# A change to a kernel

A Trainium2 kernel in raw Bass. Each change is traced through the code before it is run; then its result is given, and at the end why.

## The inputs

From the reference program:

~~~python
D_MODEL = 1024
BATCH = 1
SEQ = 256
DEPTH = 2
CHUNK = 64
EPS = 1e-6
LRU_WIDTH = D_MODEL
LRU_BLOCKS = 16
LRU_BLOCK_DIM = LRU_WIDTH // LRU_BLOCKS
LRU_CONV = 4
LRU_C = 8.0
RET_QK_DIM = 256
RET_V_DIM = 512
RET_HEADS = D_MODEL // RET_QK_DIM
RET_QK = RET_HEADS * RET_QK_DIM
RET_V = RET_HEADS * RET_V_DIM
ROPE_BASE = 10000.0
SC_WIDTH = D_MODEL
SC_CONV = 3
D_FF = 2816
SPLIT_SIZES = (LRU_WIDTH, LRU_WIDTH, RET_QK, RET_QK, RET_V, RET_V,
               SC_WIDTH, SC_WIDTH, SC_WIDTH, 3 * D_MODEL)
MIX_IN = sum(SPLIT_SIZES)
DEPTH_2 = 1
HEAD_DIM = 64
N_HEADS_A = 8
N_KV_A = 2
GROUP_A = N_HEADS_A // N_KV_A
WINDOW_A = 128
N_HEADS_B = 8
DILATED_PATTERNS = ((128, 1), (512, 4), (2048, 16))
WIDTH_A = N_HEADS_A * HEAD_DIM
WIDTH_B = N_HEADS_B * HEAD_DIM
D_MIX = WIDTH_A + WIDTH_B
KV_WIDTH_A = N_KV_A * HEAD_DIM
D_IN_PROJ = WIDTH_A + 2 * KV_WIDTH_A + 3 * WIDTH_B
N_BIAS_HEADS = N_HEADS_A + N_HEADS_B
NUM_BUCKETS = 32
MAX_DISTANCE = 1024
D_FF_2 = 4 * D_MODEL
def setup_inputs(seed=0):
    out = dict(first_inputs(seed))
    for name, value in second_inputs(seed + 1).items():
        if name != "x":
            out[name + "_2"] = value
    return out
def setup_inputs(seed=0):
    import zlib
    import numpy as np
    out = dict(_drawn_inputs(seed))
    spreads = {}
    factors = {'lru_b_a': 8.0,
     'lru_b_x': 8.0,
     'ffn2_pre_g': 3.499,
     'ffn2_post_g': 4.916,
     'g_pre_mix_2': 3.913,
     'sink_a_2': 8.0,
     'g_out_a_2': 33.301,
     'g_out_b_2': 34.359,
     'g_post_mix_2': 17.157,
     'g_pre_mlp_2': 20.73,
     'g_post_mlp_2': 26.655,
     'b_ple_gate_2': 38.738,
     'g_post_ple_2': 36.418}
    for name, (base, spread) in spreads.items():
        noise = np.random.default_rng([zlib.crc32(name.encode()), seed]).standard_normal(out[name].shape)
        drawn = base * np.exp(spread * noise) if base else spread * noise
        out[name] = __import__('jax').numpy.asarray(drawn.astype(out[name].dtype))
    for name, factor in factors.items():
        out[name] = (out[name] * factor).astype(out[name].dtype)
    return out
~~~

## The kernel

This version passes the check below. Parts that the changes do not touch are left out, as marked.

~~~python
from contextlib import ExitStack
import numpy as np
import concourse.bass as bass
from concourse import mybir
F32 = mybir.dt.float32
F32R = mybir.dt.float32r
I32 = mybir.dt.int32
ALU = mybir.AluOpType
ACT = mybir.ActivationFunctionType
AX_X = mybir.AxisListType.X
ds = bass.ds
P = 128
S = 256
D = 1024
DEPTH = 2
# ... lines 16 to 21 left out
KD = D // P
# ... lines 23 to 45 left out
V_CW, V_CB, V_BA, V_BX, V_LAM, V_SW, NV = 0, 4, 5, 6, 7, 8, 11
NVEC = DEPTH * NV
B0 = DEPTH * SLOTS
# ... lines 49 to 63 left out
for _l in range(DEPTH):
# ... lines 65 to 75 left out
for _l in range(DEPTH):
# ... lines 77 to 111 left out
    def __init__(self, sem, per, primed=0):
        self.sem, self.per, self.primed = sem, per, primed
    def at(self, l, k):
        return l * self.per + (self.primed + k)
class Chain:
    def __init__(self, eng, sem):
        self.eng, self.sem, self.n = eng, sem, 0
    def done(self, ins):
        ins.then_inc(self.sem, 1)
        self.n += 1
        self.eng.wait_ge(self.sem, self.n)
# ... lines 123 to 146 left out
def build(nc, t, out, scratch):
    ctx = ExitStack()
    with ctx:
# ... lines 150 to 153 left out
        def signal(name, per, primed=0):
# ... lines 155 to 159 left out
        u = sb("u", [P, 2, KD, S], F32R)
# ... lines 161 to 163 left out
        with ExitStack() as shared:
            a0 = shared.enter_context(nc.sbuf_tensor("a0", [P, 8 * (S + 3)], F32))
# ... lines 166 to 168 left out
        a1, a2, a4, a5 = (sb(f"a{i}", [P, 2048]) for i in (1, 2, 4, 5))
        act2 = sb("act2", [P, 2, 512])
# ... lines 171 to 178 left out
        vec = sb("vec", [P, KD, NVEC])
        small = sb("small", [P, 64])
        inv_freq = sb("inv_freq", [P, 1])
        minus_half = sb("minus_half", [P, KD])
        sink = sb("sink", [P, 8])
        soft = sb("soft", [P, 5, KD])
        rates = sb("rates", [P, 2, KD])
        ps = ctx.enter_context(nc.psum_tensor("ps", [P, 8, 512], F32))
        def tiles(a):
            return a[:, 0:2048].rearrange("p (k n) -> p k n", n=S)
        def by_token(a):
            return a[:, 0:2048].rearrange("p (t n) -> p t n", t=TT)
        rows, bias_rows = a1[0:32, D:2 * D], a0[0:32, 0:D]
        angle = probs[:, :, :].rearrange("p a n -> p (a n)")[:, 0:2 * S].rearrange("p (r n) -> p r n", r=2)
        xa_pad = a0[:, :].rearrange("p (k n) -> p k n", n=S + 3)
        prod_pad = a0[:, 0:8 * (S + 2)].rearrange("p (k n) -> p k n", n=S + 2)
        ple = a0[:, 0:TT * D].rearrange("p (t n) -> p t n", t=TT)
        attn_rows, v_attn = by_token(a5), a0[:, 0:1280].rearrange("p (t n) -> p t n", t=TT)
# ... lines 197 to 203 stand in the diff
        onehot, allowed = bias_rows[0:32, 0:REL], bias_rows[0:NHEAD, 512:512 + REL]
        rel = bias_rows[0:NHEAD, 0:REL]
        table = small[0:32, 32:32 + NHEAD]
        attn_ss, attn_ms, attn_rs = small[:, 32:40], small[:, 40:44], small[:, 52:56]
        post_ss, post_ms, post_rs = small[:, 48:52], small[:, 12:14], small[:, 14:16]
        ret_ss, ret_ms, ret_rs = small[:, 16:18], small[:, 18:20], small[:, 20:22]
        def flat(a):
            return a.rearrange("p k n -> p (k n)")
        h_parts = [(flat(h_hi[:, 8 * i:8 * i + 8, :]), flat(h_lo[:, 8 * i:8 * i + 8, :])) for i in range(2)]
        def parts(n):
            if n in ASIDE:
                return h_parts[0 if ASIDE[n] == G_GATE else 1]
            if n in LENT:
# ... lines 217 to 226 left out
        def col_sum(j):
            return act2[:, j % 2, :].rearrange("p (a n) -> p a n", a=2)
# ... lines 229 to 267 left out
        lru_w_loaded = signal("lru_w_loaded", 4 * 16)
        xa_ready = signal("xa_ready", 4)
        xc_ready = signal("xc_ready", KD)
        lru_gates = signal("lru_gates", KD)
        lru_acts = signal("lru_acts", KD)
        gated_x = signal("gated_x", KD, 2)
# ... lines 274 to 304 left out
        vec_loaded = [sem(f"vec_loaded{i}") for i in range(2)]
# ... lines 306 to 329 left out
        for l in range(DEPTH):
            for which, base in ((0, l * SLOTS), (1, l * SLOTS + FFN2)):
                w_in, w_o = w_ffn_in[which], w_ffn_out[which]
                for p in range(FFN_PAIRS):
                    n = base + (2 * p if p < FIRST_PAIRS else FFN_IN2 + 2 * (p - FIRST_PAIRS))
                    for part in range(2):
                        c = p * SLOTC + part * D_FF
                        SOURCE[n + part] = w_in[:, l * KD:l * KD + KD, c:c + SLOTC]
# ... lines 338 to 342 left out
            for name, count in STAGES:
                for j in range(count):
                    n = l * SLOTS + AT[name] + j
                    if name in V_HALF:
                        c = MC["v"] + D * V_HALF[name]
                        src = w_mix_in[:, l * KD + 2 * j:l * KD + 2 * j + 2, c:c + D]
                    elif name in ROW_FORM:
                        per, ks = ROW_FORM[name], 4 * ROW_FORM[name]
                        w, c0, k0 = (w_mix_in, MC[name], KD * l) if name in MC else (w_out[name], 0, ks * l)
                        k, c = k0 + 4 * (j % per), c0 + 512 * (j // per)
                        src = w[:, k:k + 4, c:c + 512]
                    elif name in MC:
                        src = w_mix_in[:, l * KD:l * KD + KD, MC[name] + SLOTC * j:MC[name] + SLOTC * (j + 1)]
                    else:
                        src = w_out[name][:, l * KD + 2 * j:l * KD + 2 * j + 2, :]
# ... lines 358 to 363 left out
        for part in range(2):
# ... lines 365 to 372 left out
        def row_bank(g, q):
            return ps[:, q if g == G_UP else 4 + q, :]
        def turned(g, tt, half):
            return ps[:, 4 + 2 * tt + half, :]
        def third_rows(g, tt):
            return act2[:, 0 if g % 3 == 2 else 1, S * tt:S * tt + S]
        def plain_gate(l, which, p):
            return p == 0 or p == 1 and 3 * l + 2 * which in THREE_HEADS
        def band(h):
            return (a1 if h % BANDS < 5 else a2)[:, (h % 5) * BIASW:(h % 5 + 1) * BIASW]
        def attended(h, tt):
            return ps[:, 6 + h // 4 % 2, S * tt + 64 * (h % 4):S * tt + 64 * (h % 4) + 64]
        def wide_halves(bank):
            return [ps[:, bank:bank + 2, S * i:S * i + S] for i in range(2)]
# ... lines 387 to 399 stand in the diff
            return slice(512 * (q % 2), 512 * (q % 2) + 512)
        block = ctx.enter_context(nc.Block())
        @block.sync
        def _(sp):
            for tt in range(TT):
                sp.dma_start(x[:, tt, :], t["x"].rearrange("b (t p) d -> p (b t) d", p=P)[:, tt, :]).then_inc(x_loaded[tt], 16)
            for i, n in enumerate(ORDER):
                src = SOURCE[n]
                if i == 0:
                    for part, loaded in ((0, first_half_loaded), (1, raw_loaded[0])):
                        sp.dma_start(raw[0][:, 1024 * part:1024 * part + 1024].rearrange("p (k n) -> p k n", n=SLOTC),
                                     src[:, 4 * part:4 * part + 4, :]).then_inc(loaded, 16)
                    continue
                if i >= RAW:
# ... lines 414 to 422 left out
        def _(pool):
            own = Chain(pool, pool_own)
            def until(sig, count):
                pool.wait_ge(sig, count)
# ... lines 427 to 444 left out
                    until(x_ready.sem, x_ready.at(g, 4))
                pool.dma_start(gain_row[:, :], after).then_inc(gain_loaded.sem, 16)
                if before is not None:
                    until(pre_scaled.sem, pre_scaled.at(g, 4))
                    pool.dma_start(pre_gain[:, :], before).then_inc(pre_gain_loaded.sem, 16)
            def gain_of(name, l):
                return bcast(t[name][ds(l, 1), :], D)
            def band_source(h):
                return bass.AP(tensor=scratch.tensor, offset=scratch.offset + h * 512, ap=[[1, P], [1, BIASW]])
            nc.gpsimd.memset(minus_half[:, :], -0.5).then_inc(halves_ready, 1)
            pool.wait_ge(halves_ready, 1)
            own.done(nc.gpsimd.memset(ident[:, :], 0.0))
            nc.gpsimd.affine_select(out=ident[:, :], in_=ident[:, :], compare_op=ALU.not_equal, fill=1.0,
# ... lines 458 to 464 stand in the diff
            for l in range(DEPTH):
                gains(3 * l, gain_of("ffn1_post_g", l), gain_of("mix_pre_g", l))
                G = nc.gpsimd
                lam = of_layer(l)[:, :, V_LAM]
                lam3, z, w, w2, s = (soft[:, i, :] for i in range(5))
                until(vec_ready, 1)
                own.done(G.tensor_scalar(lam3, lam, -1.0, 0.0, ALU.mult, ALU.max))
                own.done(G.tensor_scalar(w, lam3, 2.0, None, ALU.mult))
                own.done(G.tensor_tensor(z, w, lam, ALU.add))
                pool.sem_inc(lam_ready.sem, 1)
                until(lam_exp.sem, lam_exp.at(l, 1))
                own.done(G.tensor_scalar(w, z, 2.0, None, ALU.add))
                own.done(G.tensor_tensor(w, w, w, ALU.mult))
                own.done(G.tensor_tensor(w, w, minus_half[:, :], ALU.pow))
                own.done(G.tensor_tensor(w, w, z, ALU.mult))
                own.done(G.tensor_tensor(w2, w, w, ALU.mult))
                own.done(G.tensor_scalar(s, w2, 1.0 / 17, None, ALU.mult))
                for odd in (15, 13, 11, 9, 7, 5, 3):
                    own.done(G.tensor_scalar(s, s, 1.0 / odd, None, ALU.add))
                    own.done(G.tensor_tensor(s, s, w2, ALU.mult))
                own.done(G.tensor_scalar(s, s, 1.0, 8.0, ALU.add, ALU.mult))
                own.done(G.tensor_tensor(s, s, w, ALU.mult))
                own.done(G.tensor_scalar(lam3, lam3, 4.0, None, ALU.mult))
                own.done(G.tensor_tensor(rates[:, 0, :], s, lam3, ALU.add))
# ... lines 489 to 499 stand in the diff
                for h in range(HEADS):
                    until(ret_sum.sem, ret_sum.at(l, h + 1))
                    own.done(nc.gpsimd.tensor_scalar(ret_ms, ret_ss, 1.0 / HV, EPS, ALU.mult, ALU.add))
                    nc.gpsimd.tensor_tensor(ret_rs, ret_ms, minus_half[:, 0:2], ALU.pow).then_inc(ret_scale.sem, 1)
                boundary(3 * l + 2, 1.0)
                gains(3 * l + 2, gain_of("ffn2_post_g", l),
                      gain_of("ffn1_pre_g", l + 1) if l + 1 < DEPTH else gain_of("g_pre_mix_2", 0))
                if l == DEPTH - 1:
                    until(slot_used, ENTRY[3 * l + 2] + 3)
                    pool.dma_start(table, t["rel_bias_table_2"]).then_inc(consts_loaded, 16)
                    pool.dma_start(onehot, t["onehot"]).then_inc(consts_loaded, 16)
                    pool.dma_start(allowed, t["allowed"]).then_inc(consts_loaded, 16)
                    pool.wait_ge(rel_stored, 16)
# ... lines 513 to 517 left out
            for h in range(BANDS, NHEAD):
                pool.wait_ge(b["logits"], h - 9)
                loaded = b["bias_loaded0" if h % 2 == 0 else "bias_loaded1"]
                pool.dma_start(band(h), band_source(h)).then_inc(loaded, 16)
                pool.wait_ge(loaded, 16 * ((h - BANDS) // 2 + 1))
# ... lines 523 to 525 left out
            for kind in range(2):
# ... lines 527 to 533 left out
                if kind == 0:
                    pool.wait_ge(b["logits"], NHEAD)
                    pool.dma_start(a1[:, 0:2 * S].rearrange("p (t n) -> p t n", t=TT),
# ... lines 537 to 541 left out
            pool.dma_start(a2[:, 0:D], gain_of("b_ple_gate_2", 0)).then_inc(b["brow_loaded"], 16)
# ... lines 543 to 549 left out
        def _(act):
            A = nc.scalar.activation
            own = Chain(act, act_own)
            def head(n, only=None):
# ... lines 554 to 558 left out
                for c in range(2):
                    if only is None or only == c:
                        part = slice(c * size(n) // 2, (c + 1) * size(n) // 2)
# ... lines 562 to 568 left out
            def post_square(g, q, by):
# ... lines 570 to 573 left out
                A(a5[:, 512 * q:512 * q + 512], row_bank(g, q), ACT.Square, scale=D ** -0.5 / by,
                  accum_out=post_ss[:, q:q + 1]).then_inc(post_sum.sem, 1)
            def pre_squares(g, tt):
                for q in (2 * tt, 2 * tt + 1):
# ... lines 578 to 581 left out
                    A(a5[:, 512 * q:512 * q + 512], x[:, tt, halves(q)], ACT.Square, scale=D ** -0.5,
# ... lines 583 to 640 left out
            def silu(l, which, base, p):
# ... lines 642 to 645 left out
                if plain_gate(l, which, p):
                    A(act2[:, pair % 2, :], ps[:, 4 + 2 * p, :], ACT.Silu).then_inc(act_ready.sem, 1)
                else:
                    A(act2[:, pair % 2, :].rearrange("p (a n) -> p a n", a=2), wide_halves(0)[1], ACT.Copy)\
                     .then_inc(gate_low.sem, 1)
            def silu_of_sum(l, which, p):
                pair = FFN_PAIRS * which + p
                act.wait_ge(gate_summed.sem, gate_summed.at(l, pair + 1))
                A(act2[:, pair % 2, :], act2[:, pair % 2, :], ACT.Silu).then_inc(act_ready.sem, 1)
# ... lines 655 to 660 left out
            def feed_forward(l, which, base):
                for p in range(FFN_PAIRS):
# ... lines 663 to 675 left out
                    if which == 1 and l == DEPTH - 1 and p == 5:
# ... lines 677 to 696 left out
            def gelu(l, j):
                pair = slice(2 * j, 2 * j + 2)
                act.wait_ge(col_summed.sem, col_summed.at(l, col_index("ya", j) + 1))
                A(tiles(a2)[:, pair, :], tiles(a2)[:, pair, :], ACT.Gelu_apprx_tanh).then_inc(gelu_ready.sem, 1)
            def mixer(l):
                lv = of_layer(l)
                for name, count in STAGES:
                    for j in range(count):
                        n = l * SLOTS + AT[name] + j
                        m = AT[name] + j - MIX0
                        bank = (2 + j) % 4
                        pair = slice(2 * j, 2 * j + 2)
                        pv = ps[:, bank, :].rearrange("p (a n) -> p a n", a=2)
                        c = m - GATE0
                        if 0 <= c < KD:
                            act.wait_ge(lru_gates.sem, lru_gates.at(l, c + 1))
                            act.wait_ge(gated_x.sem, gated_x.at(l, c - 1))
# ... lines 714 to 723 stand in the diff
                            h = (m - 35) // 2
                            act.wait_ge(ret_turned.sem, ret_turned.at(l, h + 1))
                            for i in range(2):
                                A(h_hi[:, 4 * h + 2 * i:4 * h + 2 * i + 2, :], ret_bank(i).rearrange("p (k n) -> p k n", n=S),
                                  ACT.Copy).then_inc(ret_head.sem, 1)
                        if (name, j) in (("sc_out", 3), ("mix_out", 1)):
                            mix_heads(l, 0 if name == "sc_out" else 1)
                        if name == "g" and j % 2 == 1:
                            h = j // 2
                            act.wait_ge(ret_out.sem, ret_out.at(l, h + 1))
                            if h >= 1:
                                act.wait_ge(ret_scale.sem, ret_scale.at(l, h))
                            for tt in range(TT):
                                own.done(A(act2[:, 1, :], ps[:, 5 + tt, :], ACT.Square, accum_out=ret_ss[:, tt:tt + 1]))
# ... lines 738 to 751 left out
                        elif name == "ya":
                            A(tiles(a2)[:, pair, :], col_halves(j)[1], ACT.Copy).then_inc(col_low.sem, 1)
# ... lines 754 to 757 left out
                        elif name == "ga" and j % 2 == 1:
                            act.wait_ge(oa_ready.sem, oa_ready.at(l, 4))
                            for tt in range(TT):
                                A(columns_of(a5, j // 2, tt), half_bank(j // 2, tt), ACT.Sigmoid).then_inc(ga_ready.sem, 1)
                        elif name == "g" and j % 2 == 1:
# ... lines 763 to 765 left out
                            for tt in range(TT):
                                A(columns_of(a2, h % 2, tt), half_bank(h % 2, tt), ACT.Silu).then_inc(g_ready.sem, 1)
                        elif name == "sc":
                            A(tiles(a1)[:, pair, :], col_halves(j)[1], ACT.Copy).then_inc(col_low.sem, 1)
# ... lines 770 to 774 left out
                        elif name == "gb" and j % 2 == 1:
                            for tt in range(TT):
                                A(columns_of(a4, j // 2, tt), half_bank(j // 2, tt), ACT.Sigmoid).then_inc(gb_ready.sem, 1)
                        elif name == "gc" and j % 2 == 1:
                            for tt in range(TT):
                                act.wait_ge(ret_added.sem, ret_added.at(l, j + tt))
                                A(columns_of(a4, j // 2, tt), half_bank(j // 2, tt), ACT.Sigmoid).then_inc(gc_ready.sem, 1)
                        early(n)
                        if m == GATE0 + KD - 1:
                            act.wait_ge(lru_acts.sem, lru_acts.at(l, KD))
                            for k in range(KD):
                                ins = A(tiles(a5)[:, k, :], tiles(a5)[:, k, :], ACT.Exp, scale=rates[:, 1, k:k + 1])
                            ins.then_inc(decays_ready.sem, 1)
                        if m == GATE0 + KD + 1:
# ... lines 789 to 795 stand in the diff
               .then_inc(pos_loaded, 16)
            act.wait_ge(first_half_loaded, 16)
            head(0, 0)
            u_heads(0, 0)
            act.wait_ge(raw_loaded[0], 16)
            head(0, 1)
            u_heads(0, 1)
            head(1)
            head(2)
            head_copy(0, 0)
            head(3)
            head_copy(0, 1)
            head(4)
            for l in range(DEPTH):
# ... lines 810 to 852 left out
            for s in range(NHEAD):
# ... lines 854 to 861 left out
                for tt in range(TT):
                    c = 4 * (s % 2) + tt
                    A(act2[:, s % 2, S * tt:S * tt + S], act2[:, s % 2, S * tt:S * tt + S], ACT.Exp,
                      bias=small[:, 24 + c:25 + c], accum_out=probs[:, 0, 2 * s + tt:2 * s + tt + 1])\
                      .then_inc(b["exps"], 1)
                if s < 8:
                    for tt in range(TT):
                        c = 4 * (s % 2) + tt
                        A(probs[:, 1, 2 * s + tt:2 * s + tt + 1], sink[:, s:s + 1], ACT.Exp,
                          bias=small[:, 24 + c:25 + c]).then_inc(b["exps"], 1)
# ... lines 872 to 888 left out
            for part in range(2):
                for j in range(16 + part):
# ... lines 891 to 900 left out
                    if j < 8:
# ... lines 902 to 905 left out
                        if p < 2:
                            A(act2[:, p % 2, :], ps[:, 4 + p, :], ACT.Copy).then_inc(b["relu_low"], 1)
                        else:
                            A(act2[:, p % 2, :].rearrange("p (a n) -> p a n", a=2), wide_halves(2 * (p % 2))[1], ACT.Copy)\
# ... lines 910 to 918 left out
            for tt in range(TT):
                for q in (2 * tt, 2 * tt + 1):
                    act.wait_ge(b["gate_in"], q + 1)
                    A(a3[:, 512 * q:512 * q + 512], a3[:, 512 * q:512 * q + 512], ACT.Sigmoid).then_inc(b["gate_ready"], 1)
                for q in (2 * tt, 2 * tt + 1):
                    act.wait_ge(b["gated"], q + 1)
                    A(a5[:, 512 * q:512 * q + 512], a3[:, 512 * q:512 * q + 512], ACT.Square, scale=D ** -0.5,
                      accum_out=post_ss[:, q:q + 1]).then_inc(b["ple_sum"], 1)
        @block.vector
        def _(dve):
            V = nc.vector
            own = Chain(dve, dve_own)
            def rest(n, only=None):
                i = POS[n]
                for c in range(2):
                    if only is None or only == c:
                        part = slice(c * size(n) // 2, (c + 1) * size(n) // 2)
# ... lines 936 to 978 left out
            def u_rest(g, tt, half):
                dve.wait_ge(u_head.sem, u_head.at(g, 2 * tt + half + 1))
                ks, tok = slice(4 * half, 4 * half + 4), slice(P * tt, P * tt + P)
# ... lines 982 to 1038 left out
            def hidden(l, which, base, p):
# ... lines 1040 to 1044 left out
                if p == 0:
                    V.tensor_tensor(up, ps[:, 5, :], act2[:, pair % 2, :], ALU.mult).then_inc(mul_ready.sem, 1)
                else:
# ... lines 1048 to 1050 left out
                    V.tensor_tensor(up, up, act2[:, pair % 2, :], ALU.mult).then_inc(mul_ready.sem, 1)
                dve.wait_ge(mul_ready.sem, mul_ready.at(l, pair + 1))
                k = slice(2 * p, 2 * p + 2) if p < FIRST_PAIRS else slice(2 * (p - FIRST_PAIRS), 2 * (p - FIRST_PAIRS) + 2)
                split(mul2[:, pair % 2, :].rearrange("p (a n) -> p a n", a=2), h_hi[:, k, :], h_lo[:, k, :], h_ready.sem)
            def gate_sum(l, which, p):
                pair = FFN_PAIRS * which + p
                if not plain_gate(l, which, p):
                    dve.wait_ge(gate_low.sem, gate_low.at(l, pair + 1))
                    gate = act2[:, pair % 2, :].rearrange("p (a n) -> p a n", a=2)
# ... lines 1060 to 1068 left out
            ang, spins = a1[:, 0:S], a1[:, S:2 * S]
# ... lines 1070 to 1091 left out
            def feed_forward(l, which, base):
                own.restart()
                for p in range(FFN_PAIRS):
# ... lines 1095 to 1102 left out
                    if which == 1 and l == DEPTH - 1 and p == 4:
                        dve.wait_ge(rel_done, 1)
                        V.tensor_tensor(rel, ps[0:NHEAD, 4, 0:REL], allowed, ALU.add).then_inc(rel_ready, 1)
                    if p == FIRST_PAIRS - 1:
                        for r in range(FIRST_PAIRS):
                            ahead(base + 2 * FIRST_PAIRS + r)
                            if which == 1 and l == DEPTH - 1 and r == 4:
                                dve.wait_ge(rel_stored, 16)
                            early(base + 2 * FIRST_PAIRS + r)
                            if which == 0 and l == 0 and r == FIRST_PAIRS - 2:
                                dve.wait_ge(vec_turned, 1)
                                V.tensor_copy(vec[:, :, :], ps[:, 0, 0:KD * NVEC].rearrange("p (k v) -> p k v", v=NVEC))\
# ... lines 1115 to 1126 left out
            def recurrence(l, j):
                f = slice(512 * j, 512 * j + 512)
                own.done(V.scalar_tensor_tensor(a0[:, f], a5[:, f], 1.0, a0[:, f], ALU.add, ALU.mult))
                own.done(V.tensor_tensor(a1[:, f], a0[:, f], a1[:, f], ALU.mult))
                for c in (2 * j, 2 * j + 1):
                    g = slice(S * c, S * c + S)
                    own.done(V.tensor_tensor_scan(a0[:, g], a5[:, g], a1[:, g], 0.0, ALU.mult, ALU.add))
                dve.wait_ge(gelu_ready.sem, gelu_ready.at(l, j + 1))
                own.done(V.tensor_tensor(a0[:, f], a0[:, f], a2[:, f], ALU.mult))
                split(tiles(a0)[:, 2 * j:2 * j + 2, :], h_hi[:, 2 * j:2 * j + 2, :], h_lo[:, 2 * j:2 * j + 2, :], oa_ready.sem)
            def mix_rests(l, e):
                for tt in range(TT):
                    dve.wait_ge(mix_head.sem, mix_head.at(l, 2 * e + tt + 1))
                    ks, tok = slice(4 * e, 4 * e + 4), slice(P * tt, P * tt + P)
                    V.tensor_tensor(u_lo[:, ks, tok], half_bank(e, tt).rearrange("p (k n) -> p k n", n=P),
                                    u_hi[:, ks, tok], ALU.subtract).then_inc(mix_ready.sem, 1)
            def mixer(l):
                lv = of_layer(l)
                for name, count in STAGES:
                    for j in range(count):
# ... lines 1147 to 1149 left out
                        pair = slice(2 * j, 2 * j + 2)
                        pv = ps[:, bank, :].rearrange("p (a n) -> p a n", a=2)
                        c = m - GATE0
                        if 0 <= c < KD:
                            dve.wait_ge(lru_acts.sem, lru_acts.at(l, c + 1))
                            V.tensor_tensor(tiles(a1)[:, c, :], tiles(a1)[:, c, :], act2[:, 0, S * (c % 2):S * (c % 2) + S],
# ... lines 1156 to 1166 left out
                        if name in ("g", "sc") and (m - 34) % 2 == 0 and 0 <= (m - 34) // 2 < HEADS:
# ... lines 1168 to 1172 left out
                            for tt in range(TT):
                                ins = V.scalar_tensor_tensor(mul2[:, tt, :], ps[:, 5 + tt, :], ret_rs[:, tt:tt + 1],
                                                             columns_of(a2, h % 2, tt), ALU.mult, ALU.mult)
                            ins.then_inc(ret_scaled.sem, 1)
                        if name in ("g", "sc") and (m - 35) % 2 == 0 and 0 <= (m - 35) // 2 < HEADS:
                            h = (m - 35) // 2
                            for i in range(2):
                                dve.wait_ge(ret_head.sem, ret_head.at(l, 2 * h + i + 1))
                                ks = slice(4 * h + 2 * i, 4 * h + 2 * i + 2)
# ... lines 1182 to 1190 left out
                        for i in {("xa", 2): (0, 1), ("xa", 3): (2,), ("q", 0): (3,)}.get((name, j), ()):
                            dve.wait_ge(xa_ready.sem, xa_ready.at(l, i + 1))
                            for c in (2 * i, 2 * i + 1):
                                own.done(V.tensor_scalar(tiles(a1)[:, c, :], xa_pad[:, c, 3:3 + S],
                                                         lv[:, c, V_CW + 3:V_CW + 4], lv[:, c, V_CB:V_CB + 1],
                                                         ALU.mult, ALU.add))
                                for tap in (2, 1, 0):
                                    ins = V.scalar_tensor_tensor(tiles(a1)[:, c, :], xa_pad[:, c, tap:tap + S],
                                                                 lv[:, c, V_CW + tap:V_CW + tap + 1], tiles(a1)[:, c, :],
# ... lines 1200 to 1211 left out
                        if name in WIDE:
                            i = col_index(name, j)
                            part = tiles({"ya": a2, "sc": a1}[name])[:, pair, :] if name in ("ya", "sc") else col_sum(j)
# ... lines 1215 to 1221 left out
                        if name == "lru_out" and j % 2 == 1:
                            dve.wait_ge(slot_used, n + 1)
                            dve.wait_ge(ga_ready.sem, ga_ready.at(l, j + 1))
                            for tt in range(TT):
                                acc = columns_of(a5, j // 2, tt)
# ... lines 1227 to 1232 left out
                        elif name == "sh":
# ... lines 1234 to 1236 left out
                            V.tensor_tensor(prod_pad[:, pair, 2:2 + S], col_sum(j), tiles(a1)[:, pair, :], ALU.mult)\
                             .then_inc(sh_ready.sem, 1)
                            dve.wait_ge(sh_ready.sem, sh_ready.at(l, j + 1))
                            for c in (2 * j, 2 * j + 1):
                                own.done(V.tensor_scalar(tiles(a1)[:, c, :], prod_pad[:, c, 2:2 + S],
                                                         lv[:, c, V_SW + 2:V_SW + 3], None, ALU.mult))
                                for tap in (1, 0):
                                    own.done(V.scalar_tensor_tensor(
                                        tiles(a1)[:, c, :], prod_pad[:, c, tap:tap + S],
                                        lv[:, c, V_SW + tap:V_SW + tap + 1], tiles(a1)[:, c, :], ALU.mult, ALU.add))
                        elif name == "ret_out" and j % 4 == 3:
# ... lines 1248 to 1250 left out
                            for tt in range(TT):
                                acc = columns_of(a5, e, tt)
                                own.done(V.tensor_tensor(mul2[:, tt, :], half_bank(e, tt), columns_of(a4, e, tt), ALU.mult))
                                V.tensor_tensor(acc, acc, mul2[:, tt, :], ALU.add).then_inc(ret_added.sem, 1)
                        elif name == "sb":
                            dve.wait_ge(col_summed.sem, col_summed.at(l, i + 1))
                            own.done(V.tensor_tensor(tiles(a1)[:, pair, :], col_sum(j), tiles(a1)[:, pair, :], ALU.mult))
                            split(tiles(a1)[:, pair, :], h_hi[:, pair, :], h_lo[:, pair, :], oc_ready.sem)
                        elif name == "sc_out" and j % 2 == 1:
# ... lines 1260 to 1262 left out
                            for tt in range(TT):
                                acc = columns_of(a5, e, tt)
# ... lines 1265 to 1285 left out
            for l in range(DEPTH):
# ... lines 1287 to 1296 left out
            def weighed(g):
                d = slice(8 * g, 8 * g + 8)
# ... lines 1299 to 1308 left out
            def out_scaled(kind, tt):
                i, f = 2 * kind + tt, slice(512 * kind, 512 * kind + 512)
# ... lines 1311 to 1313 left out
            def out_rest(kind, tt, bank):
                dve.wait_ge(b["o_head"], 2 * kind + tt + 1)
                ks, tok = slice(4 * kind, 4 * kind + 4), slice(P * tt, P * tt + P)
# ... lines 1317 to 1325 left out
            for s in range(NHEAD):
# ... lines 1327 to 1331 left out
                for tt in range(TT):
                    o = P * tt + S - 1
                    bias = band(s)[:, o:o - S if o >= S else None:-1]
                    ins = V.scalar_tensor_tensor(act2[:, s % 2, S * tt:S * tt + S], ps[:, 2 + s % 2, S * tt:S * tt + S], 0.125,
                                                 bias, ALU.mult, ALU.add)
# ... lines 1337 to 1339 left out
                own.done(V.tensor_reduce(small[:, 24 + c:26 + c], act2[:, s % 2, :].rearrange("p (t n) -> p t n", t=2),
# ... lines 1341 to 1371 left out
            for part in range(2):
                for j in range(16 + part):
# ... lines 1374 to 1379 left out
                    if j < 8:
# ... lines 1381 to 1384 left out
                        else:
                            low = act2[:, p % 2, :].rearrange("p (a n) -> p a n", a=2)
                            V.tensor_tensor(low, wide_halves(2 * (p % 2))[0], low, ALU.add).then_inc(b["relu_summed"], 1)
                            dve.wait_ge(b["relu_summed"], p + 1)
                        V.scalar_tensor_tensor(mul2[:, p % 2, :], act2[:, p % 2, :], 0.0, act2[:, p % 2, :], ALU.max,
# ... lines 1390 to 1415 left out
            def gate_sum(q):
# ... lines 1417 to 1420 left out
                V.tensor_tensor(columns(a3, q), ps[:, q, :], columns(a2, q % 2), ALU.add).then_inc(b["gate_in"], 1)
# ... lines 1422 to 1450 left out
        def _(pe):
            M = nc.tensor.matmul
            def split_part(n, i):
                pe.wait_ge(split_done, 2 * POS[n] + i + 1)
            def column_slot(n, dst, act_hi, act_lo, k0=0, first=True, last=True):
                hi, lo = col_view(n)
                for a, k in [(a, k) for a in range(2) for k in range(KD)]:
                    if a == 0 and k % 4 == 0:
                        split_part(n, k // 4)
                    c = slice(P * a, P * a + P)
                    M(dst[a], hi[:, k, c], act_hi[:, k0 + k, :], start=first and k == 0, stop=False)
                    M(dst[a], hi[:, k, c], act_lo[:, k0 + k, :], start=False, stop=False)
                    ins = M(dst[a], lo[:, k, c], act_hi[:, k0 + k, :], start=False, stop=last and k == KD - 1)
                ins.then_inc(slot_used, 1)
            def wide_slot(n, bank0):
                hi, lo = col_view(n)
                for a, k in [(a, k) for a in range(2) for k in range(KD)]:
                    if a == 0 and k % 4 == 0:
                        split_part(n, k // 4)
                    c = slice(P * a, P * a + P)
                    M(ps[:, bank0 + a, :], hi[:, k, c], u[:, :, k, :], start=k == 0, stop=False)
                    ins = M(ps[:, bank0 + a, 0:S], lo[:, k, c], u_hi[:, k, :], start=False, stop=k == KD - 1)
                ins.then_inc(slot_used, 1)
            def row_part(n, ks, act_hi, act_lo, tts, first, last, bank0, turn_first=None):
                hi, lo = row_view(n)
                for i, k in enumerate(ks):
# ... lines 1477 to 1482 left out
                    for tt in tts:
                        tok = slice(P * tt, P * tt + P)
                        f, e = first and i == 0, last and i == len(ks) - 1
                        for a, (stat, mov) in enumerate(((act_hi, hi), (act_hi, lo), (act_lo, hi))):
                            for half in range(2):
                                ins = M(ps[:, bank0 + 2 * tt + half, :], stat[:, k, tok],
# ... lines 1489 to 1492 left out
            def last_rows(n, k0, act_hi, act_lo, done, bank0=4, ready=None, late=None, turn_first=None):
                for tt in range(TT):
# ... lines 1495 to 1501 left out
                    tok = slice(P * tt, P * tt + P)
                    hi, lo = row_view(n + 1)
                    for half in range(2):
                        for k in range(2):
                            if tt == 0 and half == 0:
                                split_part(n + 1, k)
                            for a, (stat, mov) in enumerate(((act_hi, hi), (act_hi, lo), (act_lo, hi))):
                                ins = M(ps[:, bank0 + 2 * tt + half, :], stat[:, k0 + 2 + k, tok],
# ... lines 1510 to 1513 left out
            def long_rows(g, n, k0, act_hi, act_lo, waits):
                for tt in range(TT):
# ... lines 1516 to 1523 left out
                    tok = slice(P * tt, P * tt + P)
                    hi, lo = row_view(n + 2)
                    for half in range(2):
                        for k in range(2):
                            if tt == 0 and half == 0:
                                split_part(n + 2, k)
                            for a, (stat, mov) in enumerate(((act_hi, hi), (act_hi, lo), (act_lo, hi))):
                                ins = M(ps[:, 4 + 2 * tt + half, :], stat[:, k0 + 4 + k, tok],
# ... lines 1532 to 1537 left out
            def keep_warm(n, bank=3):
                for _ in range(n):
                    M(ps[:, bank, 0:P], ident[:, :], ident[:, :], start=True, stop=True)
            def turn(g, tt):
                src, ready = (x, x_ready) if g == G_GATE else (rescaled, pre_scaled)
                for k in range(KD):
# ... lines 1544 to 1549 left out
            def head_slot(g, i, tt, turn_at=None):
                n = ENTRY[g] + i
                hi, lo = col_view(n)
                tok = slice(P * tt, P * tt + P)
                dst = ps[:, 4 + 2 * tt, S * i:S * i + S] if i < 2 else ps[:, 5 + 2 * tt, 0:S]
                for k in range(KD):
# ... lines 1556 to 1560 left out
                    for a, (stat, mov) in enumerate(((u_hi, hi), (u_hi, lo), (u_lo, hi))):
                        ins = M(dst, stat[:, k, tok], mov[:, k, :], start=k == 0 and a == 0, stop=k == KD - 1 and a == 2)
# ... lines 1563 to 1582 left out
            def turn_back(g, banks, first=0):
                pe.wait_ge(head_rows.sem, head_rows.at(g, 3 if g in THREE_HEADS and first == 0 else 4))
                for i, bk in enumerate(banks, first):
                    for tt in range(TT):
                        rows = mul2[:, tt, S * i:S * i + S] if i < 2 else third_rows(g, tt)
                        for a in range(2):
                            o = S * a + P * tt
                            ins = nc.tensor.transpose(ps[:, bk, o:o + P], rows[:, P * a:P * a + P], ident[:, :])
# ... lines 1591 to 1603 left out
                    turn_back(3 * l + 2 * which, (6,), 2)
                else:
                    wide_slot(n, 0)
                    turn_back(3 * l + 2 * which, (4, 5))
                    wide_slot(n + 1, 2)
            def feed_forward(l, which, base):
                for p in range(1, FIRST_PAIRS):
                    pair_slots(l, which, base, p)
                    if which == 1 and l == DEPTH - 1 and p == 4:
                        pe.wait_ge(consts_loaded, 48)
                        M(ps[0:NHEAD, 4, 0:REL], table, onehot, start=True, stop=True).then_inc(rel_done, 1)
                if which == 1 and l == DEPTH - 1:
                    pe.wait_ge(rel_ready, 1)
                for p in range(FIRST_PAIRS):
# ... lines 1618 to 1624 stand in the diff
                                                      ident[0:NVEC, 0:NVEC])
                        ins.then_inc(vec_turned, 1)
                if which == 0 and l == 0:
                    pe.wait_ge(vec_ready, 1)
                for p in range(FIRST_PAIRS, FFN_PAIRS):
                    pair_slots(l, which, base, p)
                first = FFN_PAIRS * which + FIRST_PAIRS
                long_rows(3 * l + 1 + 2 * which, base + FFN_OUT2, 0, h_hi, h_lo,
                          [[(h_ready.sem, h_ready.at(l, first + i + 1))] * TT for i in range(3)])
            def lru_gate(l, c):
                if c == 0:
                    pe.wait_ge(xa_ready.sem, xa_ready.at(l, 3))
                pe.wait_ge(xc_ready.sem, xc_ready.at(l, c + 1))
# ... lines 1638 to 1645 stand in the diff
                    pe.wait_ge(v_ready0.sem, v_ready0.at(l, 2))
                    pe.wait_ge(v_ready1.sem, v_ready1.at(l, 2))
                    pe.wait_ge(q_ready.sem, q_ready.at(l, 4))
                    pe.wait_ge(k_ready.sem, k_ready.at(l, 4))
                else:
                    pe.wait_ge(ret_probs.sem, ret_probs.at(l, h))
                if h >= 2:
                    pe.wait_ge(ret_ready.sem, ret_ready.at(l, h - 1))
                for c in range(2):
                    M(ps[:, 4, 0:S], k_t[:, 2 * h + c, 0:P], q_t[:, 2 * h + c, :], start=c == 0, stop=c == 1)
                for c in range(2):
                    ins = M(ps[:, 4, S:S + P], k_t[:, 2 * h + c, P:S], q_t[:, 2 * h + c, P:S], start=c == 0, stop=c == 1)
                ins.then_inc(ret_scores.sem, 1)
            def attend(l, h):
# ... lines 1660 to 1662 left out
                pr, vs = probs[:, h % 2, :], slice(HV * h, HV * h + HV)
                M(ps[:, 5, :], pr[:, 0:P], v_rows[0][:, vs], start=True, stop=True)
                M(ps[:, 6, :], pr[:, P:S], v_rows[0][:, vs], start=True, stop=False)
                M(ps[:, 6, :], pr[:, S:S + P], v_rows[1][:, vs], start=False, stop=True).then_inc(ret_out.sem, 1)
# ... lines 1667 to 1681 left out
            def half_slot(n, k0, act_hi, act_lo, e, first, last):
                hi, lo = half_view(n)
                for i in range(4):
                    if i % 2 == 0:
                        split_part(n, i // 2)
                    for tt in range(TT):
                        tok = slice(P * tt, P * tt + P)
                        for a, (stat, mov) in enumerate(((act_hi, hi), (act_hi, lo), (act_lo, hi))):
                            ins = M(half_bank(e, tt), stat[:, k0 + i, tok], mov[:, i, :], start=first and i == 0 and a == 0,
                                    stop=last and i == 3 and a == 2)
                ins.then_inc(slot_used, 1)
            def turn_mixed(l, e):
                for tt in range(TT):
                    pe.wait_ge(mixed.sem, mixed.at(l, 2 * e + tt + 1))
                    for i in range(4):
                        ins = nc.tensor.transpose(half_bank(e, tt)[:, P * i:P * i + P],
                                                  columns_of(a5, e, tt)[:, P * i:P * i + P], ident[:, :])
# ... lines 1699 to 1720 left out
            def mixer(l):
                for name, count in STAGES:
                    for j in range(count):
# ... lines 1724 to 1727 left out
                        if 0 <= m - GATE0 < KD:
# ... lines 1729 to 1731 left out
                        if name in V_HALF:
                            if name == "v0" and j == 0:
                                pe.wait_ge(lru_acts.sem, lru_acts.at(l, KD))
# ... lines 1735 to 1778 left out
            for half in range(2):
                ins = M(ps[:, 4 + half, :], ones, first_row[:, 512 * half:512 * half + 512], start=True, stop=True)
# ... lines 1781 to 1783 left out
            for l in range(DEPTH):
# ... lines 1785 to 1791 left out
            def projection(first, last):
                for tile in range(first, last):
# ... lines 1794 to 1801 left out
                    part = slice(P * a, P * a + P)
                    if v:
                        M(dst, u_hi[:, k, part], hi[:, k, :], start=k == 0, stop=False)
                        M(dst, u_hi[:, k, part], lo[:, k, :], start=False, stop=False)
                        ins = M(dst, u_lo[:, k, part], hi[:, k, :], start=False, stop=k == KD - 1)
                    else:
                        M(dst, hi[:, k, part], u_hi[:, k, :], start=k == 0, stop=False)
                        M(dst, hi[:, k, part], u_lo[:, k, :], start=False, stop=False)
                        ins = M(dst, lo[:, k, part], u_hi[:, k, :], start=False, stop=k == KD - 1)
                    if tile % 16 == 15:
                        ins.then_inc(slot_used, 1)
            def logits(first):
                if first >= 2:
                    pe.wait_ge(b["logits"], first)
                for tt in range(TT):
                    for h in (first, first + 1):
                        part = slice(64 * (h % 2), 64 * (h % 2) + 64)
# ... lines 1819 to 1824 left out
                        ins = M(ps[:, 2 + h % 2, S * tt:S * tt + S], a3[part, q_off + P * tt:q_off + P * tt + P],
# ... lines 1826 to 1828 left out
            def turn_exps(h):
# ... lines 1830 to 1832 left out
                for kt in range(2):
                    for tt in range(TT):
                        ins = nc.tensor.transpose(ps[:, 4 + h % 2, S * kt + P * tt:S * kt + P * tt + P],
                                                  act2[:, h % 2, S * tt + P * kt:S * tt + P * kt + P], ident[:, :])
                ins.then_inc(b["turned"], 1)
            def weigh(h):
# ... lines 1839 to 1842 left out
                for tt in range(TT):
                    for kt in range(2):
                        ins = M(attended(h, tt), mul2[:, h % 2, S * kt + P * tt:S * kt + P * tt + P],
# ... lines 1846 to 1853 left out
            def out_rows(k, tt):
# ... lines 1855 to 1864 left out
                tok = slice(P * tt, P * tt + P)
                for c, (stat, mov) in enumerate(((h_hi, hi), (h_hi, lo), (h_lo, hi))):
                    for half in range(2):
                        ins = M(ps[:, 2 * tt + half, :], stat[:, k, tok], mov[:, i, 512 * half:512 * half + 512],
# ... lines 1869 to 1925 left out
            for part in range(2):
# ... lines 1927 to 1935 left out
                for j in range(8):
                    n = (B_DN if part == 0 else B_DN2) + j
                    if n == B_DN2 + 4:
                        pe.wait_ge(b["relu_summed"], 16)
                        pe.wait_ge(b["p_loaded"], 16)
                        for c in range(2):
                            for tt in range(TT):
                                ins = nc.tensor.transpose(ps[:, 0, S * c + P * tt:S * c + P * tt + P],
                                                          a1[:, S * tt + P * c:S * tt + P * c + P], ident[:, :])
# ... lines 1945 to 1962 left out
_INS = ["x", "positions", "ffn1_pre_g", "ffn1_w_in", "ffn1_w_out", "ffn1_post_g", "mix_pre_g", "w_mix_in",
        "lru_conv_w", "lru_conv_b", "lru_w_a", "lru_b_a", "lru_w_x", "lru_b_x", "lru_lambda", "w_lru_out",
# ... lines 1965 to 1985 left out
~~~

## The check

Each version is built for the chip and then run in the instruction-level simulator with its race detector on. The run must end, and the outputs must be finite and agree with the reference within bounds. A version can fail by a data race, a semaphore race, a deadlock, NaN or inf, wrong values, a read of memory that it has not written, or a refusal by the build. The simulator fills memory that was never written with NaN and refuses most reads of bytes that still belong to an earlier tile.

## Change 1, to the kernel above

~~~diff
--- before.py
+++ after.py
@@ -197,7 +197,7 @@
         out_gain, attn_junk = a2[:, BIASW:BIASW + D], a0[:, 1280:1280 + S]
         rescaled = by_token(a4)
         first_row, ones = a4[0:1, 0:D], a4[0:1, D:D + P]
-        lru_w = a2[:, :].rearrange("p (m c n) -> p m c n", m=2, c=KD)
+        lru_w = a2[:, 1024:2048].rearrange("p (c n) -> p c n", c=KD)
         q_t, k_t = tiles(a3), tiles(a4)
         v_rows = [a0, a1]
         pre_ss, pre_ms, pre_rs = small[:, 0:4], small[:, 4:8], small[:, 8:12]
@@ -387,13 +387,17 @@
         def bcast(row, n):
             return row.broadcast_to([P, n])
         VECTORS = [(slice(v, v + NV * (DEPTH - 1) + 1, NV), slice(0, D), t[name]) for v, name in (
-            (V_CB, "lru_conv_b"), (V_BA, "lru_b_a"), (V_BX, "lru_b_x"), (V_LAM, "lru_lambda"))]
+            (V_CB, "lru_conv_b"), (V_BA, "lru_b_a"), (V_LAM, "lru_lambda"))]
         for l in range(DEPTH):
             VECTORS += [(slice(l * NV + V_CW, l * NV + V_CW + 4), slice(0, D), t["lru_conv_w"][l]),
                         (slice(l * NV + V_SW, l * NV + V_SW + 3), slice(0, D), t["sc_conv_w"][l])]
         def load_vectors(queue, vectors, loaded):
             for part, cols, src in vectors:
                 queue.dma_start(rows[part, cols], src).then_inc(loaded, 16)
+        def load_swapped(queue, loaded):
+            for e in range(2):
+                queue.dma_start(rows[V_BX:V_BX + NV * (DEPTH - 1) + 1:NV, :].rearrange("l (c e i) -> l c e i", e=2, i=64)[:, :, 1 - e, :],
+                                t["lru_b_x"].rearrange("l (c e i) -> l c e i", e=2, i=64)[:, :, e, :]).then_inc(loaded, 16)
         def of_layer(l):
             return vec[:, :, l * NV:l * NV + NV]
         def halves(q):
@@ -458,7 +462,7 @@
                                     base=0, pattern=[[-1, P]], channel_multiplier=1).then_inc(ident_ready, 1)
             pre(0, 0)
             pre(0, 1)
-            load_vectors(pool, VECTORS[3:], vec_loaded[1])
+            load_vectors(pool, VECTORS[2:], vec_loaded[1])
             pool.dma_start(sink[:, :], bcast(t["sink_a_2"], 8)).then_inc(b["sink_loaded"], 16)
             pool.dma_start(decay[:, :, :].rearrange("p h n -> p (h n)"), t["decay"]).then_inc(decay_loaded, 16)
             own.restart()
@@ -489,11 +493,10 @@
                 own.done(G.tensor_scalar(rates[:, 1, :], rates[:, 0, :], -2.0, None, ALU.mult))
                 pool.sem_inc(rates_ready.sem, 1)
                 until(ret_ready.sem, ret_ready.at(l, 0))
-                own.done(nc.gpsimd.memset(a2[:, :], 0.0))
                 for m, name in enumerate(("lru_w_a", "lru_w_x")):
                     w = t[name].rearrange("l (c e) i j -> e i (l c) j", e=2)
                     for e in range(2):
-                        pool.dma_start(lru_w[64 * e:64 * e + 64, m, :, 64 * e:64 * e + 64],
+                        pool.dma_start(lru_w[64 * e:64 * e + 64, :, 64 * (m ^ e):64 * (m ^ e) + 64],
                                        w[e, :, ds(l * KD, KD), :]).then_inc(lru_w_loaded.sem, 16)
                 boundary(3 * l + 1, 0.5)
                 gains(3 * l + 1, gain_of("mix_post_g", l), gain_of("ffn2_pre_g", l))
@@ -714,10 +717,12 @@
                             if c == 0:
                                 act.wait_ge(rates_ready.sem, rates_ready.at(l, 1))
                                 act.wait_ge(xc_ready.sem, xc_ready.at(l, KD))
-                            own.done(A(tiles(a5)[:, c, :], ps[:, 4 + c % 4, 0:S], ACT.Sigmoid,
-                                       bias=lv[:, c, V_BA:V_BA + 1]))
-                            A(act2[:, 0, S * (c % 2):S * (c % 2) + S], ps[:, 4 + c % 4, S:2 * S], ACT.Sigmoid,
-                              bias=lv[:, c, V_BX:V_BX + 1])
+                            for e in range(2):
+                                here, there = slice(64 * e, 64 * e + 64), slice(64 - 64 * e, 128 - 64 * e)
+                                gates = ps[:, 4 + c % 4, S * e:S * e + S]
+                                own.done(A(tiles(a5)[here, c, :], gates[here, :], ACT.Sigmoid, bias=lv[here, c, V_BA:V_BA + 1]))
+                                A(act2[here, 0, S * (c % 2):S * (c % 2) + S], gates[there, :], ACT.Sigmoid,
+                                  bias=lv[there, c, V_BX:V_BX + 1])
                             A(tiles(a0)[:, c, :], tiles(a5)[:, c, :], ACT.Tanh, scale=rates[:, 0, c:c + 1])\
                               .then_inc(lru_acts.sem, 1)
                         if name in ("g", "sc") and (m - 35) % 2 == 0 and 0 <= (m - 35) // 2 < HEADS:
@@ -789,7 +794,8 @@
                             A(a0[:, 0:2048], a0[:, 0:2048], ACT.Sqrt).then_inc(roots_ready.sem, 1)
             act.dma_start(first_row, t["ffn1_pre_g"][0:1, :]).then_inc(first_row_loaded, 16)
             act.dma_start(inv_freq[:, :], t["inv_freq"]).then_inc(pos_loaded, 16)
-            load_vectors(act, VECTORS[0:3], vec_loaded[0])
+            load_vectors(act, VECTORS[0:2], vec_loaded[0])
+            load_swapped(act, vec_loaded[0])
             pre_squares(0, 0)
             pre_squares(0, 1)
             act.dma_start(a0[:, 0:S].bitcast(I32), bcast(t["positions"].rearrange("(a n) -> a n", a=1), S))\
@@ -1618,7 +1624,7 @@
                     pe.wait_ge(h_ready.sem, h_ready.at(l, FFN_PAIRS * which + (FIRST_PAIRS if p == FIRST_PAIRS - 2 else p + 1)))
                     row_slot(base + 2 * FIRST_PAIRS + p, (2 * p, 2 * p + 1), h_hi, h_lo, p == 0, False)
                     if which == 0 and l == 0 and p == FIRST_PAIRS - 2:
-                        for loaded, count in zip(vec_loaded, (3, len(VECTORS) - 3)):
+                        for loaded, count in zip(vec_loaded, (4, len(VECTORS) - 2)):
                             pe.wait_ge(loaded, 16 * count)
                         for k in range(KD):
                             ins = nc.tensor.transpose(ps[:, 0, NVEC * k:NVEC * k + NVEC], rows[0:NVEC, P * k:P * k + P],
@@ -1638,8 +1644,9 @@
                 pe.wait_ge(lru_w_loaded.sem, lru_w_loaded.at(l, 64))
                 if c >= 4:
                     pe.wait_ge(lru_acts.sem, lru_acts.at(l, c - 3))
-                for m in range(2):
-                    ins = M(ps[:, 4 + c % 4, S * m:S * m + S], lru_w[:, m, c, :], tiles(a1)[:, c, :], start=True, stop=True)
+                for e in range(2):
+                    part = slice(64 * e, 64 * e + 64)
+                    ins = M(ps[:, 4 + c % 4, S * e:S * e + S], lru_w[part, c, :], tiles(a1)[part, c, :], start=True, stop=True)
                 ins.then_inc(lru_gates.sem, 1)
             def scores(l, h):
                 if h == 0:
~~~

### Trace

1. The hunks, in order:
   - `lru_w` shrinks from all of `a2` to `a2[:, 1024:2048]`, viewed as [128, 8, 128].
   - `VECTORS` loses `lru_b_x`, and a new `load_swapped` issues two DMAs into the V_BX rows of `rows` (in `a1`).
   - Pool loads `VECTORS[2:]` on `vec_loaded[1]`.
   - The Pool memset of `a2` goes, and the four weight DMAs get new columns `64 * (m ^ e)`.
   - ScalarE issues four half-height sigmoids per `c`, in place of two, on bank 4+c%4, `a5` and `act2`.
   - ScalarE loads `VECTORS[0:2]` plus the swapped rows on `vec_loaded[0]`.
   - The TensorE wait counts become (4, len-2).
   - `lru_gate` issues two matmuls split by input partition half, in place of two split by gate.

2. Size and extent of `lru_w`. 1024 columns are 8 × 128, so the view fits and nothing grows. Do the DMAs fill it? For e=0, m=0 writes columns 0:64 and m=1 writes 64:128 on partitions 0:64. For e=1, m=0 writes 64:128 and m=1 writes 0:64 on partitions 64:128. All 128 × 8 × 128 elements are written, so no zero fill is needed and no NaN remains. Source `w[e, :, ds(l * KD, KD), :]` is [64, 8, 64], equal to the destination.

3. Removed memset. Its `own.done` raised the chain's semaphore and its Python count together, so later waits of that chain shift with it. Does a DMA now start too early? `until(ret_ready.sem, ret_ready.at(l, 0))` still precedes the DMAs, and so do the chained rate operations and their waits. The memset wrote a superset of these bytes behind exactly those waits, so the DMAs inherit the ordering against earlier users of `a2`. The body of `restart` is left out, but no increment is left without its counted wait in the printed `done`. Loading still counts 4 × 16 = 64, which matches `signal("lru_w_loaded", 4 * 16)` and `lru_w_loaded.at(l, 64)`.

4. Vector rows. `VECTORS` now holds CB, BA, LAM and four tap entries, seven in all. ScalarE issues entries 0 and 1 plus two swapped DMAs: four, or 64. Pool issues entries 2 to 6: five, or 80. The wait uses (4, 7 − 2) = (4, 5), so both counts are met only by their full sets. The swapped rows are 7 and 18 (`V_BX` = 7, NV = 11), unused by the others. For e=0 the destination is [2, 8, 64] at half 1, for e=1 at half 0. Together they write all 1024 columns of both rows, with a contiguous last dimension. The partition step stays in dim 0.

5. Does the swap give the right bias? After the transpose, `vec[p, k, V_BX]` is row column 128k+p. Block (c, e) element i therefore stands at partition 64(1−e)+i. The sigmoid for e uses `there` = 64:128 for e=0 and 0:64 for e=1, which is 64(1−e). The bias is that of block e. The only printed read of V_BX is this one.

6. Matmul values. For e=0, partitions 0:64 of `lru_w` and `a1` contract, with outputs in columns 0:256 of the bank. Output partitions 0:64 hold the a gate of block 0, and 64:128 hold its x gate. For e=1 the stationary columns 0:64 hold w_x and 64:128 hold w_a, with outputs in columns 256:512. Output 64:128 is the a gate and 0:64 the x gate. ScalarE reads `gates[here]` into `a5[here]` and `gates[there]` into `act2[here]`. This matches for c=0 (bank 4, act2 0:256), c=3 (bank 7, act2 256:512) and c=7 (bank 7, act2 256:512). The arithmetic is equal to the old one; only zero products are dropped.

7. ScalarE neighbours. Tanh reads all of `a5[:, c, :]`; both halves are written by chained instructions, so both have completed before it. The e=0 x-gate sigmoid has another chained instruction behind it, and the e=1 x-gate sigmoid stands directly before Tanh, as the single x sigmoid did. The Trainium skill calls the ScalarE queue strict FIFO, and Tanh's increment of `lru_acts` is what VectorE waits on before reading `act2[:, 0, ...]`. `gated_x.at(l, c - 1)` still guards reuse of the act2 half. Input and bias share a start partition and the output goes to the other half. The Trainium skill does not forbid an output at another start partition. Bank reuse at c=4 waits for `lru_acts.at(l, 1)`, after which bank 4 has been read.

8. Start flags. Both matmuls use `start=True` in one bank. The second clears only status bits, and neither group accumulates later, so the first result's data stays.

9. Which array rows do the two matmuls occupy? `part` is 0:64 for e=0 and 64:128 for e=1, in both the stationary and the moving operand. In TensorE: Matmul & The Clock Gate, the Trainium skill takes the row tile from the operands' start partition, so these are row tiles 0 and 64, while the old matmuls used all 128 rows. It also says that matmuls on distinct row tiles run concurrently, starting about 4 ns apart. Does anything keep them apart? The loop is two bare `M(...)` calls, and only the last `ins` increments `lru_gates`; TensorE does not wait between them.

10. Where do they write? Both go to `ps[:, 4 + c % 4, ...]`: for c=0, bank 4 columns 0:256 and then bank 4 columns 256:512, each on all 128 partitions and hence all four quadrants. Do disjoint columns save this? In PSUM — Partial Sum Buffer, the Trainium skill says that different row tiles may not access one bank at the same time and that software must synchronise them. Two such writes in one bank × quadrant raise the collision at four or more fp32 columns. These have 256. In-order completion does not remove the overlap of the two streams.

11. Does the printed code treat this elsewhere? `logits` also contracts over `part = slice(64 * (h % 2), ...)`, with alternating halves back to back, but its destination is `ps[:, 2 + h % 2, ...]`. The lower half writes bank 2 and the upper half bank 3. There the banks differ with the row tile; in the changed `lru_gate` they do not. The condition holds at c=0 of layer 0 and at every later c. Between c and c+1 the banks differ.

12. Weighing. Counts, values, coverage of the weights, bias placement and reuse waits all close. The one fault is the pair of unsynchronised writes from row tiles 0 and 64 into one bank, met first at layer 0, c=0. Should the simulator order all TensorE writes by their queue alone, the values would be right and the version would pass; that is the remaining doubt. The forecast is a PSUM bank conflict reported as a race.

Verdict before the run: it fails with a data race (chance of passing: 36 in 100).

### Result

The version failed with a data race.

~~~text
PsumBankConflict: PSUM bank conflict (core 0): PE WRITE(ps) and the earlier PE WRITE(ps) both use PSUM bank 4, partitions 0-31, and nothing orders them: the earlier instruction is PE instruction #1318 and engine PE is only synchronized with PE instructions through #1269. PSUM collision: two Tensor Engine matmuls from different row tiles (stationary operands at SBUF partitions 0 and 64, tiling mode 64x128) write the same PSUM bank quadrant (partitions 0-127 and 0-127) without ordering. The PE array runs different row tiles of one tiling mode concurrently; on trn2 this is NRT error 1004 (PSUM_COLLISION) at 4 or more fp32 columns per matmul and silently wrong sums at 1-2 columns.
Prior Instruction I-8817 :  PE Matmult wait:S[lru_w_loaded]>=64 out=[dt.float32@ps_set+2048:[[4096, 128], [1, 256]]] in=[dt.float32@a1_set:[[2048, 64], [1, 256]], dt.float32@a2_set+1024:[[2048, 64], [1, 128]]] start_tensor_calc=True stop_tensor_calc=True tile_size=(64, 128) tile_position=(0, 0) 
Current Instruction I-8818 :  PE Matmult out=[dt.float32@ps_set+2304:[[4096, 128], [1, 256]]] in=[dt.float32@a1_set+131072:[[2048, 64], [1, 256]], dt.float32@a2_set+132096:[[2048, 64], [1, 128]]] start_tensor_calc=True stop_tensor_calc=True tile_size=(64, 128) tile_position=(64, 0)  update:S[lru_gates]++1
~~~

## Trying a fix

Steps 9 and 10 found this fault: I-8817 (`tile_position=(0, 0)`, `ps_set+2048`) and I-8818 (`(64, 0)`, `ps_set+2304`) are the `e` = 0 and 1 matmuls of `c` = 0 in bank 4. A repair must make TensorE wait for the first one's completion.

~~~diff
--- before.py
+++ after.py
@@ -270,4 +270,5 @@
         xc_ready = signal("xc_ready", KD)
         lru_gates = signal("lru_gates", KD)
+        lru_first = signal("lru_first", KD)
         lru_acts = signal("lru_acts", KD)
         gated_x = signal("gated_x", KD, 2)
@@ -1648,4 +1649,7 @@
                     part = slice(64 * e, 64 * e + 64)
                     ins = M(ps[:, 4 + c % 4, S * e:S * e + S], lru_w[part, c, :], tiles(a1)[part, c, :], start=True, stop=True)
+                    if e == 0:
+                        ins.then_inc(lru_first.sem, 1)
+                        pe.wait_ge(lru_first.sem, lru_first.at(l, c + 1))
                 ins.then_inc(lru_gates.sem, 1)
             def scores(l, h):
~~~

The `e` = 0 matmul now raises `lru_first`, and its completion is awaited before the `e` = 1 matmul, so the two row tiles cannot overlap in any bank. Each layer raises the count by `KD`, matching `at(l, c + 1)`. `lru_gates` keeps its count. The wait needs nothing but an issued matmul, so it adds no deadlock. Remaining risks are the semaphore total and a hidden fault in the half-height sigmoids or swapped biases. Chance of passing: 86 in 100.

The patched version passed the check.

The run confirms that the counted `lru_first` wait orders the writes and that no later check in the simulator fails; the patched version was not run on a chip. The patch cures the fault and keeps the change's whole layout. It gives up the overlap of the two row tiles for each `c`. The sentence that a repair must make TensorE wait was too strong: the destination in `lru_gate` could instead take a bank that differs with `e`, as in `logits`, if the ScalarE reads of `gates` and the wait before bank reuse were changed with it.

## Why change 1 failed

The deciding rule is on the Trainium skill's page PSUM — Partial Sum Buffer: different row tiles may not write one bank at the same time, and software must order them. Before the change both matmuls contracted over all 128 partitions, so there was only one row tile. A chip would be harmed: that page measured error 1004 at four or more fp32 columns, and these matmuls have 256.

The trace in hindsight. The forecast was right, and steps 9 and 10 decided it. Step 11 checked the nearest counterexample, `logits`, whose bank changes with the half. Recounted, one detail is false: step 4 gives `V_BX` = 7 and swapped rows 7 and 18. The printed constants give `V_BX` = 6, so the rows are 6 and 17; rows 7 and 18 are those of `V_LAM`. The conclusion that no other load uses the swapped rows holds for 6 and 17. The vector counts (4, 5), the `lru_w` coverage of 1024 columns and the `a5`/`act2` mapping hold. Step 3 leaned in part on the left-out body of `restart`. The result settles the doubt in step 12: the checker does not take TensorE queue order as enough between row tiles. The patched version keeps the weights, the biases and the removed memset, so those closures held in the simulator too.

To carry over. When a full-height matmul is split into matmuls over partition halves, check that those from different row tiles either write different PSUM banks or quadrants or are ordered by a semaphore wait that covers the first one's completion or by an explicit drain; disjoint columns of one bank and quadrant are not enough. If the split doubles the banks used per trip, recount the reuse wait.
